# A change to a kernel

A Trainium2 kernel in Tile for eight cores. Each change is traced through the code before it is run; then its result is given, and at the end why.

## The inputs

From the reference program:

~~~python
D_MODEL = 2048
BATCH = 1
SEQ = 512
DEPTH = 1
CHUNK = 64
CONV_WIDTH = D_MODEL
CONV_K = 3
SSM_WIDTH = D_MODEL // 2
SSM_GROUP = 16
SSM_GROUPS = SSM_WIDTH // SSM_GROUP
SSM_STATE = 64
DT_MIN = 0.001
DT_MAX = 0.1
RMS_EPS = 1e-6
_SIZES = (CONV_WIDTH, CONV_WIDTH, CONV_WIDTH, CONV_WIDTH,
          SSM_WIDTH, SSM_WIDTH,
          D_MODEL, D_MODEL)
N_IN = int(sum(_SIZES))
SPLITS = tuple(int(s) for s in np.cumsum(_SIZES)[:-1])
D_MIX = D_MODEL
WIDTH_A = D_MIX // 2
WIDTH_B = D_MIX - WIDTH_A
CHUNK_2 = 128
HEADS_A = 8
DH_A = WIDTH_A // HEADS_A
HEADS_B = 16
DH_B = WIDTH_B // HEADS_B
Q_BLOCK = 128
EPS = 1e-6
SPLIT_SIZES = (WIDTH_A, WIDTH_A, WIDTH_A, WIDTH_B, WIDTH_B, WIDTH_B, WIDTH_B, HEADS_B)
D_IN = sum(SPLIT_SIZES)
_drawn_inputs = setup_float32
def setup_float32(seed=0):
    out = dict(first_inputs(seed))
    for name, value in second_inputs(seed + 1).items():
        if name != "x":
            out[name + "_2"] = value
    return out
def setup_float32(seed=0):
    import zlib
    import numpy as np
    out = dict(_drawn_inputs(seed))
    spreads = {}
    factors = {'norm_g': 5.152,
     'a_re': 64.0,
     'a_im': 64.0,
     'log_dt': 64.0,
     'b_re': 64.0,
     'b_im': 64.0,
     'c_re': 64.0,
     'c_im': 64.0,
     'b_glu': 200.0,
     'b_ada_2': 4.881,
     'ln_v_b_2': 8.0,
     'd_skip': 3.435,
     'w_glu': 4.84,
     'w_out_b': 2.993}
    for name, (base, spread) in spreads.items():
        noise = np.random.default_rng([zlib.crc32(name.encode()), seed]).standard_normal(out[name].shape)
        drawn = base * np.exp(spread * noise) if base else spread * noise
        out[name] = __import__('jax').numpy.asarray(drawn.astype(out[name].dtype))
    for name, factor in factors.items():
        out[name] = (out[name] * factor).astype(out[name].dtype)
    return out
def setup_inputs():
    return {k: jnp.asarray(v).astype(jnp.bfloat16) for k, v in setup_float32(0).items()}
~~~

## The kernel

This version passes the check below. Parts that the changes do not touch are left out, as marked.

~~~python
import math
import numpy as np
import concourse.bass as bass
from concourse import mybir
_AX = ("core_a", "core_b", "hbm")
def input_shard_spec():
    col3 = (None, None, _AX)
    grp = (None, _AX, None)
    return {
        "x": col3, "norm_g": (None, _AX),
        "conv_w": col3, "w_out_a": col3, "w_glu": col3, "w_out_b": col3, "w_o": col3, "w_out_2": col3,
        "a_re": grp, "a_im": grp, "log_dt": (None, _AX),
        "b_re": (None, _AX, None, None), "b_im": (None, _AX, None, None),
        "c_re": (None, _AX, None, None), "c_im": (None, _AX, None, None),
        "d_skip": grp, "b_glu": (None, _AX), "final_g": (_AX,),
        "norm_g_2": (None, _AX), "ln_v_g_2": (None, _AX), "ln_v_b_2": (None, _AX),
        "w_s_2": (None, _AX, None, None), "b_s_2": (None, _AX, None), "b_f_2": (None, _AX),
        "final_g_2": (_AX,),
    }
def kernel(tc, ins, outs):
    nc = tc.nc
    BF, F32 = mybir.dt.bfloat16, mybir.dt.float32
    A = mybir.AluOpType
    ACT = mybir.ActivationFunctionType
    X = mybir.AxisListType.X
    V, S, G, T, SY = nc.vector, nc.scalar, nc.gpsimd, nc.tensor, nc.sync
    out = outs[0]
    GRP = [list(range(8))]
    D, EPS, TWO_PI = 2048, 1e-6, 6.283184
    MAGIC = 12582912.0
# ... lines 31 to 46 left out
    with es:
# ... lines 48 to 52 left out
        paux = es.enter_context(tc.psum_pool(name="paux", bufs=3))
        ET = mybir.EngineType
        es.enter_context(tc.manual_schedule(engines={ET.PE, ET.DVE, ET.Activation, ET.SP, ET.Pool}))
        def acc(shape, dt=F32):
            return pacc.tile(shape, dt, name="acc", tag="acc")
        def aux(shape, dt=F32):
            return paux.tile(shape, dt, name="aux", tag="aux")
        def sb(shape, dt, name, tag=None, bufs=None):
            kw = {}
            if bufs:
                kw["bufs"] = bufs
            return ap_.tile(shape, dt, name=name, tag=tag or name, **kw)
        def table(name):
            S.preload_act_table_set(name)
        xs = sb([128, 4, 256], BF, "xs", tag="xq")
        SY.dma_start(out=xs[:], in_=ins["x"][0].rearrange("(k p) n -> p k n", p=128))
        cb = cp.tile([128, 448], BF, name="cb")
        S.dma_start(out=cb[:, 0:192], in_=cb_d[:, 0:192])
        gcb = cp.tile([128, 2], BF, name="gcb")
        S.dma_start(out=gcb[:], in_=ins["norm_g"][0].rearrange("(b p) -> p b", p=128))
        pid = SY.partition_id()
        def slab(i):
            return wp.tile([128, 16, 258 if i == 5 else 256], BF, name="w", tag="w%d" % i)
        def wcol(src, off, n):
            return src[0, :, bass.ds(pid * n + off, n)].rearrange("(k p) n -> p k n", p=128)
        def wfull(src):
            return src[0].rearrange("(k p) n -> p k n", p=128)
        w_v = slab(0)
        wv_src = ins["w_in"][0, :, bass.ds(pid * 256, 256)].rearrange("(r c p) n -> p r c n", c=2, p=128)
# ... lines 82 to 84 left out
        prow2 = cp.tile([8, 128], BF, name="prow2")
        SY.dma_start(out=prow2[0:4, :], in_=ins["a_re"][0].rearrange("(q a) p -> q (a p)", a=2))
        SY.dma_start(out=prow2[4:8, :], in_=ins["a_im"][0].rearrange("(q a) p -> q (a p)", a=2))
        ldt = cp.tile([4, 2], BF, name="ldt")
        SY.dma_start(out=ldt[:], in_=ins["log_dt"][0].rearrange("(q a) -> q a", a=2))
        prow = cp.tile([64, 128], BF, name="prow")
# ... lines 91 to 98 left out
        cf = cp.tile([128, 580], F32, name="cf")
        epst = cp.tile([128, 2], F32, name="epst")
        uf, blk16, glm, gpm = cf[:, 0:128], cf[:, 128:256], cf[:, 256:384], cf[:, 384:388]
        identf, iota = cf[:, 388:516], cf[:, 516:580]
        epsc = epst[:, 0:1]
        wz = sb([128, 512], BF, "wz", tag="rho")
        V.memset(wz[:], 0.0)
        V.memset(epst[:, 0:1], EPS)
# ... lines 107 to 109 left out
        def warm(n):
            for _ in range(n):
                T.matmul(p_wz[:], lhsT=wz[:, 0:128], rhs=wz[:], start=True, stop=True)
# ... lines 113 to 117 left out
        gcol = cp.tile([128, 2], F32, name="gcol")
# ... lines 119 to 121 left out
        hT = gp_.tile([128, 8, 2, 512], BF, name="hT", tag="gA")
        sxg = gp_.tile([128, 8, 4], F32, name="sxg")
        shg = gp_.tile([128, 8, 2], F32, name="shg")
        ybg = gp_.tile([128, 8, 512], BF, name="ybg")
        yag = gp_.tile([128, 8, 2, 512], BF, name="yag", tag="gB")
        yb2g = gp_.tile([128, 8, 512], BF, name="yb2g")
        def bc(cc, i, dst, src, pat):
            cc.remote_dma_broadcast_einops(dst, src, remote_sem=cc.sems[i], repeat=pat)
            cc.wait_inc(cc.sems[i], 16, acquire=[dst])
        _ctx = es.enter_context(contextlib.ExitStack())
        cc = _ctx.enter_context(tc.collective(replica_groups=GRP, shared_outs=[hT[:], sxg[:], shg[:], ybg[:], yag[:], yb2g[:]], sems=10))
        for c in range(2):
            p_x = aux([128, 4, 128], BF)
            for k in range(4):
                T.transpose(p_x[:, k], xs[:, k, 128 * c:128 * c + 128], identb)
            for hh in range(2):
                o = slice(256 * hh, 256 * hh + 256)
                V.tensor_scalar(hown[:, c, o], p_x[:, 2 * hh:2 * hh + 2].rearrange("p k t -> p (k t)"), gcol[:, c:c + 1], None, A.mult)
                bc(cc, 2 * c + hh, hT[:, :, c, o], hown[:, c, o], "R p t -> S p R t")
                if c + hh == 0:
                    V.tensor_copy(w_v[0:1, 9, 0:1], hown[0:1, 0, 0:1])
                    SY.dma_start(out=wv_dst[:, 4:8, 1], in_=wv_src[:, 4:8, 1])
                    SY.dma_start(out=cb[:, 192:448], in_=cb_d[:, 192:448])
                    bc(cc, 9, sxg[:], ssq[:], "R p k -> S p R k")
            S.copy(xot[:, c], p_x[:].rearrange("p k t -> p (k t)"))
        xotf = xot
        warm(7)
        bre = cp.tile([128, 4, 16], BF, name="bre")
        bim = cp.tile([128, 4, 16], BF, name="bim")
# ... lines 151 to 156 left out
        def gated_slab(i):
            t = slab(i)
            V.tensor_copy(t[0:1, 0, 0:1], hown[0:1, 1, 511:512])
            return t
        w_cg = gated_slab(1)
        for q in range(2):
# ... lines 163 to 171 left out
        cfb = cp.tile([128, 388], BF, name="cfb")
        SY.dma_start(out=cfb[:], in_=cf_d[:, :])
        cld = cp.tile([128, 2, 2, 64], BF, name="cld")
# ... lines 175 to 181 left out
        def load_ad(s):
            t = slab(0) if s == 2 else gated_slab((4, 6)[s])
            SY.dma_start(out=t[:, :, 0:256], in_=wcol(ins["w_ada_2"], 2048 * s, 256))
            w_ad.append(t)
# ... lines 186 to 194 left out
        bad_bc = cp.tile([128, 256], BF, name="bad_bc")
        SY.dma_start(out=bad_bc[:], in_=ins["b_ada_2"][0, bass.ds(pid * 256 + 4096, 256)].unsqueeze(0).partition_broadcast(128))
        fg_bc = cp.tile([128, 256], BF, name="fg_bc")
        SY.dma_start(out=fg_bc[:], in_=ins["final_g"][:].unsqueeze(0).partition_broadcast(128))
        fg2_bc = cp.tile([128, 256], BF, name="fg2_bc")
        SY.dma_start(out=fg2_bc[:], in_=ins["final_g_2"][:].unsqueeze(0).partition_broadcast(128))
        lnb_bc = cp.tile([128, 128], BF, name="lnb_bc")
        SY.dma_start(out=lnb_bc[:], in_=ins["ln_v_b_2"][:, :].partition_broadcast(128))
        bf_bc = cp.tile([128, 2], BF, name="bf_bc")
        SY.dma_start(out=bf_bc[:], in_=ins["b_f_2"][:, :].partition_broadcast(128))
        wsl = cp.tile([128, 128], BF, name="wsl")
        SY.dma_start(out=wsl[:], in_=ins["w_s_2"][0, 0])
        bsr = cp.tile([1, 128], BF, name="bsr")
# ... lines 208 to 224 left out
        def load_late(src, which):
# ... lines 226 to 233 left out
            elif which == "g2":
                late["g2"] = slab(3)
                V.tensor_copy(late["g2"][0:1, 0, 0:1], src)
                for q in range(2):
                    SY.dma_start(out=late["g2"][:, 8 * q:8 * q + 8, 0:128], in_=wcol(ins["w_in_2"], 6144, 128)[:, 8 * q:8 * q + 8])
            else:
                late["w2"] = slab(4)
                V.tensor_copy(late["w2"][0:1, 0, 0:1], src)
                for q in range(2):
                    SY.dma_start(out=late["w2"][:, 8 * q:8 * q + 8, 0:256], in_=wfull(ins["w_out_2"])[:, 8 * q:8 * q + 8])
        def proj(w, coff):
            ps = acc([128, 512])
            for kt in range(16):
                T.matmul(ps[:], lhsT=w[:, kt, coff:coff + 128], rhs=hT[:, kt // 2, kt % 2, :], start=(kt == 0), stop=(kt == 15))
            return ps
        ps_v = [acc([128, 512]) for _ in range(2)]
        def v_piece(c, hh):
            o = slice(256 * hh, 256 * hh + 256)
            for b in range(2):
                for r in range(8):
                    T.matmul(ps_v[b][:, o], lhsT=w_v[:, 2 * r + c, 128 * b:128 * b + 128], rhs=hT[:, r, c, o],
                             start=(r + c + hh == 0), stop=(r + c == 8), skip_group_check=True)
# ... lines 256 to 260 left out
        ldrow = cp.tile([4, 2, 64], BF, name="ldrow")
        V.tensor_copy(ldrow[:], ldt[:].unsqueeze(2).to_broadcast([4, 2, 64]))
        pc = cp.tile([128, 8], F32, name="pc")
# ... lines 264 to 289 left out
        def turns(ap, scr):
            V.tensor_scalar(scr, ap, MAGIC, MAGIC, A.add, A.subtract)
            yield
            V.tensor_tensor(ap, ap, scr, A.subtract)
        def weave(*gens):
            gens = list(gens)
            while gens:
                for g in list(gens):
                    try:
                        next(g)
                    except StopIteration:
                        gens.remove(g)
# ... lines 302 to 322 left out
        def split2(dst, src):
            V.tensor_copy(dst[:, 0], src)
            V.tensor_tensor(dst[:, 1], src, dst[:, 0], A.subtract)
        def bcast_rows(ps, hl, n):
            for k in range(n):
                for w in range(2):
                    T.matmul(ps[:, 128 * k:128 * k + 128], lhsT=hl[:, w, k:k + 1].to_broadcast([128, 128]), rhs=identb,
                             start=(k + w == 0), stop=(w == 1), skip_group_check=True)
        def scales():
            V.tensor_copy(sxs[:, 0], sx[:])
            yield
            V.tensor_tensor(sxs[:, 1], sx[:], sxs[:, 0], A.subtract)
            yield
# ... lines 336 to 359 left out
        v_piece(1, 1)
        rho = sb([128, 4, 2, 64], F32, "rho")
        G.tensor_copy(rho[:].rearrange("p g r n -> p g (r n)"), mag[:, 8, :].unsqueeze(2).to_broadcast([128, 4, 128]))
        G.memset(rho[:, :, :, 0:1], 0.0)
        er = sb([128, 9, 4], F32, "er")
        ei = sb([128, 9, 4], F32, "ei")
# ... lines 366 to 382 left out
        V.tensor_tensor(qi[:], qi[:], den[:], A.mult)
        b4 = lambda t: t.unsqueeze(2).to_broadcast([128, 4, 16])
        brr = sb([128, 4, 16], F32, "brr")
        bri = sb([128, 4, 16], F32, "bri")
# ... lines 387 to 392 left out
        V.tensor_tensor(brr[:], brr[:], s64[:, 1], A.subtract)
        e8 = lambda t: t[:, 0:8, :].unsqueeze(3).to_broadcast([128, 8, 4, 16])
        b8 = lambda t: t[:].unsqueeze(1).to_broadcast([128, 8, 4, 16])
        ba1 = sb([128, 8, 4, 16], F32, "ba1", tag="t4a")
        ba2 = sb([128, 8, 4, 16], F32, "ba2", tag="t4b")
# ... lines 398 to 407 left out
        for ri, src in ((0, ba1[:]), (1, bap[:, 0])):
            for a in range(2):
                sl = slice(64 * a, 64 * a + 64)
                S.copy(baz[sl, :, ri, :, a, :], src[sl])
        bazf = baz[:].rearrange("p t r g a c -> p t r (g a c)")
        sinn = trg[:, 0, 36:292].rearrange("p (g n) -> p g n", g=4)
# ... lines 414 to 422 left out
        qc = cp.tile([128, 34], F32, name="qc")
# ... lines 424 to 427 left out
        V.tensor_scalar(bgh[:], qc[:, 33:34], 0.5, None, A.mult)
        cwc = lambda k, b: cwh[:, 2 * k + b:2 * k + b + 1]
        for b in range(2):
            S.activation(cn[:, b], cv[:, b, 0:512], ACT.Copy, scale=cwc(0, b))
        cnd = sb([128, 16], F32, "cnd")
        S.activation(cnd[:], qc[:, 0:16], ACT.Tanh, scale=0.5)
        def conv(b):
            V.scalar_tensor_tensor(cn[:, b], cv[:, b, 1:513], cwc(1, b), cn[:, b], A.mult, A.add)
            V.scalar_tensor_tensor(cn[:, b], cv[:, b, 2:514], cwc(2, b), cn[:, b], A.mult, A.add)
            G.tensor_tensor(cn[:, b], cn[:, b], rx[:], A.mult)
# ... lines 438 to 447 left out
        for ri in range(2):
# ... lines 449 to 451 left out
            if ri == 0:
                V.tensor_copy(bt[:, ri], p_bt[:])
            else:
                S.copy(bt[:, ri], p_bt[:])
        ctb = sb([128, 2, 128], BF, "ctb")
# ... lines 457 to 468 left out
        for ri in range(2):
            for j in range(8):
                for g in range(4):
                    gs = slice(32 * g, 32 * g + 32)
                    T.matmul(p_v[g][:, ri], lhsT=bt[gs, ri, 7 - j], rhs=ut[gs, :, j], start=(ri + j == 0), stop=(j == 7),
                             skip_group_check=True, tile_position=(32 * g, 0))
        ctm = sb([128, 2, 128], F32, "ctm")
        G.tensor_tensor(ctm[:], ctb[:], glm.unsqueeze(1).to_broadcast([128, 2, 128]), A.mult)
        cow = sb([128, 2, 4, 16], F32, "cow")
        ctv = ctm[:].rearrange("p r (g a c) -> p r g a c", g=4, a=2)
        G.tensor_tensor(cow[:], ctv[:, :, :, 0], ctv[:, :, :, 1], A.add)
        cmx = sb([128, 4, 2, 8, 2, 16], BF, "cmx")
        co = lambda ri: cow[:, ri].unsqueeze(2).to_broadcast([128, 4, 8, 16])
        e9 = lambda t: t[:, 1:9, :].rearrange("p j g -> p g j").unsqueeze(3).to_broadcast([128, 4, 8, 16])
        c1s = []
        for ri, (i1, i2, op) in enumerate(((0, 1, A.add), (1, 0, A.subtract))):
# ... lines 485 to 489 left out
            c1s.append(c1)
        sv = sb([128, 4, 2, 64], F32, "sv")
        s2 = sb([128, 4, 2, 64], F32, "s2", tag="hown")
        for g in range(4):
            V.tensor_tensor(sv[:, g], p_v[g][:], cosn[:, g].unsqueeze(1).to_broadcast([128, 2, 64]), A.mult)
            V.tensor_tensor(s2[:, g, 0], p_v[g][:, 1], sinn[:, g], A.mult)
            V.tensor_tensor(s2[:, g, 1], p_v[g][:, 0], sinn[:, g], A.mult)
        V.tensor_tensor(sv[:, :, 0], sv[:, :, 0], s2[:, :, 0], A.add)
        V.tensor_tensor(sv[:, :, 1], sv[:, :, 1], s2[:, :, 1], A.subtract)
        ss = sb([128, 4, 2, 64], F32, "ss", tag="ang")
        fl = lambda t: t[:].rearrange("p g r n -> p (g r n)")
        V.tensor_tensor_scan(fl(ss), fl(rho), fl(sv), 0.0, A.mult, A.add)
        kl = sb([128, 8, 128], BF, "kl")
        dg0 = sb([128, 128], F32, "dg0", tag="shb")
        for hh in range(2):
            p_k = aux([128, 4, 128])
            for t in range(4):
                for ri in range(2):
                    T.matmul(p_k[:, t], lhsT=bazf[:, 4 * hh + t, ri], rhs=ctb[:, ri], start=(ri == 0), stop=(ri == 1))
            S.copy(kl[:, 4 * hh:4 * hh + 4], p_k[:])
        G.tensor_scalar(dg0[:], identf, qc[:, 32:33], None, A.mult)
        G.tensor_tensor(kl[:], kl[:], blk16.unsqueeze(1).to_broadcast([128, 8, 128]), A.mult)
        G.tensor_tensor(kl[:, 0], kl[:, 0], dg0[:], A.add)
        for ri in range(2):
            for a in range(2):
                S.activation(cmx[:, :, ri, :, a, :], c1s[ri][:], ACT.Copy, scale=glm[:, 16 * a:16 * a + 1])
        p_m = aux([128, 6])
        def ada_mv(s):
            for b in range(2):
                for kt in range(16):
                    T.matmul(p_m[:, 2 * s + b:2 * s + b + 1], lhsT=w_ad[s][:, kt, 128 * b:128 * b + 128], rhs=cndb[:, kt:kt + 1],
                             start=(kt == 0), stop=(kt == 15), skip_group_check=True)
        for b in range(2):
            ps = proj(w_bg, 128 * b)
            ada_mv(b)
            if b == 0:
                V.tensor_tensor(sv[:], ss[:], cosn.unsqueeze(2).to_broadcast([128, 4, 2, 64]), A.mult)
                V.tensor_tensor(s2[:, :, 0], ss[:, :, 1], sinn, A.mult)
                V.tensor_tensor(s2[:, :, 1], ss[:, :, 0], sinn, A.mult)
                V.tensor_tensor(sp[:, :, 0, 1:64], sv[:, :, 0, 0:63], s2[:, :, 0, 0:63], A.subtract)
                V.tensor_tensor(sp[:, :, 1, 1:64], sv[:, :, 1, 0:63], s2[:, :, 1, 0:63], A.add)
            V.tensor_tensor(cn[:, b], ps[:], cn[:, b], A.mult)
        V.scalar_tensor_tensor(zbs[:], zth[:], 1.0, zr[:], A.add, A.mult)
        md = sb([128, 4], F32, "md")
        V.tensor_tensor(md[:], p_m[:, 0:4], qc[:, 20:24], A.add)
        bc(cc, 8, shg[:], md[:, 0:2], "R p b -> S p R b")
        coef = sb([128, 2], F32, "coef")
        V.tensor_scalar(coef[:], md[:, 2:4], 1.0, None, A.add)
# ... lines 538 to 540 left out
        for t in range(8):
            T.matmul(p_y[:, :, t:8], lhsT=kl[:, t], rhs=ut[:, :, 0:8 - t], start=(t == 0), stop=False, skip_group_check=True)
        def za(b):
            ps = proj(w_za, 128 * b)
            zt = sb([128, 512], BF, "zt", tag="sgz", bufs=2)
            zr = sb([128, 512], F32, "zr", tag=("zr1", "zr0")[b])
            V.tensor_tensor(zr[:], ps[:], rx[:], A.mult)
            S.activation(zt[:], zr[:], ACT.Tanh, scale=0.5)
            zp = sb([128, 512], BF, "zp", tag=("yb2", "sgl")[b])
            V.scalar_tensor_tensor(zp[:], zt[:], 1.0, zr[:], A.add, A.mult)
            V.tensor_tensor(ya[:, b], zp[:], cn[:, b], A.mult)
            bc(cc, 4 + b, yag[:, :, b], ya[:, b], "R p t -> S p R t")
        za(0)
        ada_mv(2)
        ghl = sb([128, 2, 2], BF, "ghl")
        split2(ghl, p_m[:, 4:6])
        for g in range(4):
            for j in range(8):
                for ri in range(2):
                    T.matmul(p_y[32 * g:32 * g + 32, :, j], lhsT=cmx[:, g, ri, j].rearrange("p a c -> p (a c)"), rhs=sp[:, g, ri],
                             start=False, stop=(ri == 1 and j == 7), skip_group_check=True, tile_position=(0, 32 * g))
        yb = sb([128, 512], BF, "yb")
        table("gelu_apprx_tanh_and_others")
        S.activation(yb[:], p_y[:].rearrange("p n j -> p (n j)"), ACT.Gelu_apprx_tanh)
        bc(cc, 6, ybg[:], yb[:], "R p t -> S p R t")
        za(1)
        p_g = aux([128, 256])
# ... lines 568 to 572 left out
        def sgate(dst, w, b):
            ps = proj(w, 128 * b)
            zr = sb([128, 512], F32, "zr", tag=("zr1", "zr0")[b])
            V.tensor_tensor(zr[:], ps[:], rx[:], A.mult)
            S.activation(dst[:, b], zr[:], ACT.Tanh, scale=0.5)
# ... lines 578 to 583 left out
        ps = acc([128, 512])
# ... lines 585 to 590 left out
        V.scalar_tensor_tensor(yb2[:], sgl[:], 0.25, zbs[:], A.mult, A.mult)
        bc(cc, 7, yb2g[:], yb2[:], "R p t -> S p R t")
        p_b = aux([128, 128])
        T.matmul(p_b[:], lhsT=lnb_bc[:], rhs=wt[:], start=True, stop=False)
# ... lines 595 to 602 left out
        mg = gp_.tile([128, 2, 2, 8, 256], BF, name="mg", tag="gA")
        h2g = gp_.tile([128, 2, 2, 8, 258], BF, name="h2g")
        stg = gp_.tile([128, 2, 8, 4], F32, name="stg")
        cc = _ctx.enter_context(tc.collective(replica_groups=GRP, shared_outs=[mg[:], h2g[:], stg[:]], sems=10))
        mo = sb([128, 2, 2, 256], BF, "mo", tag="t4b")
        for h in range(2):
# ... lines 609 to 627 left out
            for b in range(2):
                V.scalar_tensor_tensor(m12s[b][:, 1], sgb[:, b, tk], 1.0, pbs[b][:], A.add, A.mult)
                V.tensor_tensor(mo[:, h, b], m12s[b][:, 0], m12s[b][:, 1], A.add)
                bc(cc, 2 * h + b, mg[:, h, b], mo[:, h, b], "R p t -> S p R t")
        load_late(mo[0:1, 1, 1, 0:1], "g")
        FB = ((w_qk, 0), (w_qk, 128), (late["ug"], 0), (late["ug"], 128))
# ... lines 634 to 641 left out
        def shift_a():
            p_s = aux([128, 4])
            for i, o in enumerate((0, 130)):
                for kt in range(16):
                    T.matmul(p_s[:, i:i + 1], lhsT=w_nv[:, kt, o:o + 128], rhs=sht[:, kt:kt + 1], start=(kt == 0), stop=(kt == 15))
            for kt in range(16):
                T.matmul(p_s[:, 2:4], lhsT=sht[:, kt:kt + 1].to_broadcast([128, 128]), rhs=w_nv[:, kt, 128:130], start=(kt == 0), stop=(kt == 15))
            split2(shl, p_s[:, 0:2])
            V.tensor_tensor(shb[:, 128:130], p_s[:, 2:4], bf_bc[:], A.add)
        def shift_b():
            p_sh = aux([128, 256])
            bcast_rows(p_sh, shl, 2)
            S.copy(shb[:, 0:128], p_sh[:, 0:128])
            S.copy(shb[:, 130:258], p_sh[:, 128:256])
        x1 = [sb([128, 512], BF, "x1", tag=("zr0", "zr1")[b]) for b in range(2)]
        h2o = sb([128, 2, 2, 256], BF, "h2o", tag="kl")
        sqs = [sb([128, 2, 2, 256], BF, "sq", tag=("sv", "ang")[h]) for h in range(2)]
        def w_o(h, b):
            tk = slice(256 * h, 256 * h + 256)
            ps = acc([128, 256])
            for k in range(2):
                for r in range(8):
                    T.matmul(ps[:], lhsT=w_wo[:, 2 * r + k, 128 * b:128 * b + 128], rhs=mg[:, h, k, r],
                             start=(r + k == 0), stop=(r + k == 8))
            V.scalar_tensor_tensor(x1[b][:, tk], ps[:], 0.5, xotf[:, b, tk], A.mult, A.add)
            V.tensor_scalar(h2o[:, h, b], x1[b][:, tk], coef[:, b:b + 1], None, A.mult)
            bc(cc, 4 + 2 * h + b, h2g[:, h, b, :, 0:256], h2o[:, h, b], "R p t -> S p R t")
            S.activation(sqs[h][:, 0, b], x1[b][:, tk], ACT.Square)
            S.activation(sqs[h][:, 1, b], x1[b][:, tk], ACT.Square, scale=qc[:, 16 + b:17 + b])
        def w_o_stats(h):
            p_st = aux([128, 4])
            for t in range(2):
                for q in range(2):
                    for b in range(2):
                        T.matmul(p_st[:, 2 * t + q:2 * t + q + 1], lhsT=sqs[h][:, q, b, 128 * t:128 * t + 128], rhs=onesb[:, 0:1],
                                 start=(b == 0), stop=(b == 1))
            sto = sb([128, 4], F32, "sto", bufs=2)
            V.tensor_copy(sto[:], p_st[:])
            bc(cc, 8 + h, stg[:, h], sto[:], "R p s -> S p R s")
        w_o(0, 0)
        w_o(0, 1)
        load_late(h2o[0:1, 0, 1, 0:1], "g2")
        FB = FB + ((late["g2"], 0),)
        shift_a()
        w_o(1, 0)
        shift_b()
        w_o_stats(0)
        w_o(1, 1)
        load_late(h2o[0:1, 1, 1, 0:1], "w2")
        w_w2 = late["w2"]
        rs1 = sb([128, 2, 2, 2], F32, "rs1")
        rb = sb([128, 512], F32, "rb", tag="rx")
        vn = sb([128, 4, 128], BF, "vn", tag="yb")
        qz = sb([128, 2, 512], BF, "qz", tag="ya")
        V.memset(qz[64:128, 0], 0.0)
        V.memset(qz[0:64, 1], 0.0)
        kt_ = sb([128, 512], BF, "kt_", tag="cn")
        nf = sb([128, 2, 512], F32, "nf", tag="baz")
        x1n = sb([128, 4, 256], F32, "x1n", tag="cmx")
        I32 = mybir.dt.int32
        def rsq(x, shape, E, n=3):
            y = sb(shape, F32, "rsy", bufs=2)
            u = sb(shape, F32, "rsu", bufs=2)
            E.tensor_scalar(y[:].bitcast(I32), x.bitcast(I32), -0.5, float(0x5F3759DF), A.mult, A.add)
            yield
            for it in range(n):
                E.tensor_tensor(u[:], y[:], y[:], A.mult)
                yield
                if E is V:
                    V.scalar_tensor_tensor(u[:], u[:], -0.5, x, A.mult, A.mult)
                    yield
                    V.scalar_tensor_tensor(x if it == n - 1 else y[:], u[:], 1.5, y[:], A.add, A.mult)
                    yield
                else:
                    E.tensor_tensor(u[:], u[:], x, A.mult)
                    E.tensor_scalar(u[:], u[:], -0.5, 1.5, A.mult, A.add)
                    E.tensor_tensor(x if it == n - 1 else y[:], u[:], y[:], A.mult)
        R1 = lambda tb: rs1[:, tb // 2, tb % 2, 0:1]
        RR = lambda tb: rs1[:, tb // 2, tb % 2, 1:2]
        dgs = {}
        def stats(h):
            st = sb([128, 2, 2], F32, "st", bufs=2)
            V.tensor_reduce(st[:].rearrange("p t s -> p (t s)"), stg[:, h].rearrange("p r s -> p s r"), X, A.add)
            yield
            q = rs1[:, h]
            V.tensor_scalar(q[:, :, 0], st[:, :, 0], 1.0 / D, EPS, A.mult, A.add)
            yield
            V.tensor_scalar(q[:, :, 1], st[:, :, 1], 1.0 / D, None, A.mult)
            yield
            V.scalar_tensor_tensor(q[:, :, 1], q[:, :, 0], EPS, q[:, :, 1], A.mult, A.add)
            yield
            yield from rsq(q, [128, 2, 2], V)
            dg = sb([128, 2, 2], BF, "dg", bufs=2)
            V.tensor_copy(dg[:, 0], q[:, :, 1])
            yield
            V.tensor_tensor(dg[:, 1], q[:, :, 1], dg[:, 0], A.subtract)
            dgs[h] = dg
        def stats2(h):
            p_r = aux([128, 256])
            bcast_rows(p_r, dgs[h], 2)
            S.copy(rb[:, 256 * h:256 * h + 256], p_r[:])
        lst = [sb([128, 2, 2], F32, "lst", bufs=2) for _ in range(2)]
        gvs = [sb([128, 2, 128], F32, "gv_", tag=("vs", "cv")[h]) for h in range(2)]
        tvs = [sb([128, 2, 130], F32, "tv", bufs=2) for h in range(2)]
        def nv_mm(h, t):
            ps = acc([128, 258])
            for k in range(2):
                for r in range(8):
                    T.matmul(ps[:], lhsT=h2g[:, h, k, r, 128 * t:128 * t + 128], rhs=w_nv[:, 2 * r + k],
                             start=(r + k == 0), stop=(r + k == 8))
            return ps
        def nv_ev(h, t, ps):
            tb = 2 * h + t
            tv, gv_ = tvs[h], gvs[h]
            V.scalar_tensor_tensor(tv[:, t], ps[:, 0:130], RR(tb), shb[:, 0:130], A.mult, A.add)
            V.scalar_tensor_tensor(vn[:, tb], ps[:, 130:258], RR(tb), shb[:, 130:258], A.mult, A.add)
            S.activation(gv_[:, t], tv[:, t, 0:128], ACT.Gelu, accum_out=lst[h][:, t, 0:1])
            sj = sb([128, 128], BF, "sj", tag="ctb")
            S.activation(sj[:], gv_[:, t], ACT.Square, accum_out=lst[h][:, t, 1:2])
            if t == 1:
                bc(cc, h, lng[:, h], lst[h][:].rearrange("p t s -> p (t s)"), "R p s -> S p R s")
        def fm_mm(h, i, mid=None):
            w, o = FB[i]
            n = 256 if h else 257
            ps = acc([128, n])
            for k in range(2):
                if k and mid:
                    mid()
                for r in range(8):
                    T.matmul(ps[:], lhsT=w[:, 2 * r + k, o:o + 128], rhs=h2g[:, h, k, r, 0:n], start=(r + k == 0), stop=(r + k == 8))
            if h == 0:
                V.tensor_copy(bfm[:, i:i + 1], ps[:, 256:257])
                if i == 0:
                    V.tensor_scalar(bfm[:, 5:6], ps[:, 256:257], -0.125, None, A.mult)
                if i > 2:
                    V.tensor_scalar(bfh[:, i:i + 1], ps[:, 256:257], 0.5, None, A.mult)
            return ps
        def fm_t(h, i, ps):
            t = sb([128, 256], F32, "fmt", tag=("ut", "sp", "sgl")[i % 3])
            V.tensor_tensor(t[:], ps[:, 0:256], rb[:, 256 * h:256 * h + 256], A.mult)
            return t
        def q_ev(h, ps):
            t = fm_t(h, 0, ps)
            for hd in range(2):
                hs = slice(64 * hd, 64 * hd + 64)
                S.activation(qz[hs, hd, 256 * h:256 * h + 256], t[hs], ACT.Identity, scale=-0.125, bias=bfm[hs, 5:6])
        def k_ev(h, ps):
            t = fm_t(h, 1, ps)
            S.activation(kt_[:, 256 * h:256 * h + 256], t[:], ACT.Identity, bias=bfm[:, 1:2])
        quads = [sb([128, 4, 256], F32, "quad", tag=("um", "xq")[h]) for h in range(2)]
        yos = [sb([128, 2, 256], BF, "yo", tag=("yb2", "zbs")[h]) for h in range(2)]
        def u_ev(h, ps):
            t = fm_t(h, 2, ps)
            S.activation(quads[h][:, 0], t[:], ACT.Gelu, bias=bfm[:, 2:3])
        def ga1(h, ps):
            t = fm_t(h, 3, ps)
            S.activation(quads[h][:, 1], t[:], ACT.Tanh, scale=0.5, bias=bfh[:, 3:4])
            return t
        def ga2(h, t):
            qd = quads[h]
            V.tensor_scalar(qd[:, 2], t[:], bfm[:, 3:4], None, A.add)
            V.scalar_tensor_tensor(qd[:, 2], qd[:, 1], 1.0, qd[:, 2], A.add, A.mult)
            V.tensor_tensor(qd[:, 0], qd[:, 0], qd[:, 2], A.mult)
        def gb1(h, ps):
            qd = quads[h]
            t = fm_t(h, 4, ps)
            S.activation(qd[:, 1], t[:], ACT.Tanh, scale=0.5, bias=bfh[:, 4:5])
            return t
        def gb2(h, t, mid=None):
            qd = quads[h]
            V.tensor_scalar(qd[:, 3], t[:], bfm[:, 4:5], None, A.add)
            if mid:
                mid()
            V.scalar_tensor_tensor(qd[:, 3], qd[:, 1], 1.0, qd[:, 3], A.add, A.mult)
        def sg1(h, i, ps):
            w = quads[h][:, i - 1]
            t = fm_t(h, i, ps)
            V.tensor_scalar(w, t[:], bfm[:, i:i + 1], -40.0, A.add, A.max)
            S.activation(w, w, ACT.Exp, scale=-1.0)
            S.activation(w, w, ACT.Ln, bias=epst[:, 1:2])
            S.activation(w, w, ACT.Exp, scale=-1.0)
            return t
        def sg2(h, i, t):
            qd = quads[h]
            V.scalar_tensor_tensor(qd[:, i - 1], t[:], bfm[:, i:i + 1], qd[:, i - 1], A.add, A.mult)
            if i == 3:
                V.scalar_tensor_tensor(qd[:, 0], qd[:, 0], 2.0, qd[:, 2], A.mult, A.mult)
        mns, vls, mus, mxs = {}, {}, {}, {}
        def forget_a(h):
            zf = tvs[h][:, :, 128:130]
            mn = sb([128, 2, 2], F32, "mn", bufs=2)
            V.scalar_tensor_tensor(mn[:], zf, -1.0, zf, A.mult, A.min)
            S.activation(mn[:], mn[:], ACT.Exp)
            S.activation(mn[:], mn[:], ACT.Ln, bias=epst[:, 1:2])
            V.tensor_scalar(zf, zf, 0.0, None, A.min)
            mns[h] = mn
        def forget_m(h):
            zf, mn = tvs[h][:, :, 128:130], mns[h]
            V.tensor_tensor(mn[:], zf, mn[:], A.subtract)
            mh = sb([128, 2, 2, 2], BF, "mh", bufs=2)
            V.tensor_copy(mh[:, 0], mn[:])
            V.tensor_tensor(mh[:, 1], mn[:], mh[:, 0], A.subtract)
            mns[h] = mh
        def forget_b(h):
            mh = mns[h]
            p_f = aux([128, 2, 2, 128])
            for t in range(2):
                for hd in range(2):
                    for w in range(2):
                        T.matmul(p_f[:, t, hd], lhsT=mh[:, w, t, hd:hd + 1].to_broadcast([128, 128]), rhs=cfb[:, 0:128],
                                 start=(w == 0), stop=(w == 1))
            for t in range(2):
                a0 = 256 * h + 128 * t
                if a0 == 0:
                    S.copy(nf[:, :, 0:128], p_f[:, 0])
                    continue
                for hd in range(2):
                    S.activation(nf[:, hd, a0:a0 + 128], p_f[:, t, hd], ACT.Identity, bias=nf[:, hd, a0 - 1:a0])
        def sgu(h, E):
            ls = sb([128, 2, 2], F32, "ls", bufs=2)
            V.tensor_reduce(ls[:].rearrange("p t s -> p (t s)"), lng[:, h].rearrange("p r s -> p s r"), X, A.add)
            yield
            mu = sb([128, 2], F32, "mu", bufs=2)
            E.tensor_scalar(mu[:], ls[:, :, 0], 1.0 / 1024, None, A.mult)
            yield
            vr = sb([128, 2], F32, "vr", bufs=2)
            E.tensor_tensor(vr[:], mu[:], mu[:], A.mult)
            yield
            E.tensor_scalar(ls[:, :, 1], ls[:, :, 1], 1.0 / 1024, None, A.mult)
            E.tensor_tensor(vr[:], ls[:, :, 1], vr[:], A.subtract)
            yield
            E.tensor_scalar(vr[:], vr[:], 0.0, EPS, A.max, A.add)
            yield
            yield from rsq(vr[:], [128, 2], E)
            mus[h] = (mu, vr)
        def sgu_v(h):
            mu, vr = mus[h]
            vls[h] = []
            for t in range(2):
                vl = sb([128, 128], BF, "vl", bufs=2)
                V.tensor_scalar(vl[:], gvs[h][:, t], mu[:, t:t + 1], vr[:, t:t + 1], A.subtract, A.mult)
                vls[h].append(vl)
        def sgu2(h):
            ps = aux([128, 256])
            for t in range(2):
                T.matmul(ps[:, 128 * t:128 * t + 128], lhsT=vls[h][t][:], rhs=wt[:], start=True, stop=True)
            mx_ = sb([128, 2, 128], F32, "mx_")
            V.scalar_tensor_tensor(mx_[:], ps[:].rearrange("p (t c) -> p t c", t=2), lg5[:],
                                   btl[:].unsqueeze(1).to_broadcast([128, 2, 128]), A.mult, A.add)
            mxs[h] = mx_
        def sgu3(h):
            mx_ = mxs[h]
            V.tensor_tensor(yos[h][:, 0], mx_[:].rearrange("p t c -> p (t c)"), quads[h][:, 0], A.mult)
            bc(cc, 2 + 2 * h, yg[:, h, 0], yos[h][:, 0], "R p t -> S p R t")
        prs, sms, ons = {}, {}, {}
        def att_l(qb):
            K = 128 * (qb + 1)
            prs[qb] = sb([128, 2, 512], BF, "pr", tag=("t4a", "hown")[qb % 2])
            sms[qb] = sb([128, 4], F32, "sm", bufs=2)
            for hd in range(2):
                hs = slice(64 * hd, 64 * hd + 64)
                ps = acc([128, 512])
                T.matmul(ps[:, 0:K], lhsT=qz[:, hd, 128 * qb:128 * qb + 128], rhs=kt_[:, 0:K], start=True, stop=False, skip_group_check=True)
                T.matmul(ps[:, K - 128:K], lhsT=identb, rhs=cmask, start=False, stop=True, skip_group_check=True)
                lg = sb([128, 512], F32, "lg", tag=("ang", "trg")[hd])
                mx = sms[qb][:, hd:hd + 1]
                sm = sms[qb][:, 2 + hd:3 + hd]
                V.tensor_tensor_reduce(lg[:, 0:K], ps[:, 0:K], nf[:, hd, 0:K], 1.0, 3.0e38, A.add, A.min, mx)
                S.activation(prs[qb][:, hd, 0:K], lg[:, 0:K], ACT.Exp, scale=-1.0, bias=mx, accum_out=sm)
        ptl = {}
        def att_t(qb):
            ptl[qb] = []
            V.reciprocal(sms[qb][:, 2:4], sms[qb][:, 2:4])
            for hd in range(2):
                pt = aux([128, 4, 128], BF)
                for kb in range(qb + 1):
                    T.transpose(pt[:, kb], prs[qb][:, hd, 128 * kb:128 * kb + 128], identb)
                pts = sb([128, 4, 128], BF, "pts", tag=("kl", "rho")[hd])
                (S.copy if hd and qb > 2 else V.tensor_copy)(pts[:, 0:qb + 1], pt[:, 0:qb + 1])
                ptl[qb].append(pts)
        def att_v(qb):
            on = sb([128, 128], BF, "on", bufs=2)
            po = aux([128, 128])
            for hd in range(2):
                hs = slice(64 * hd, 64 * hd + 64)
                for kb in range(qb + 1):
                    T.matmul(po[:, hs], lhsT=ptl[qb][hd][:, kb], rhs=vn[:, kb, hs], start=(kb == 0), stop=(kb == qb))
            V.scalar_tensor_tensor(on[:].rearrange("p (h d) -> p h d", h=2), po[:].rearrange("p (h d) -> p h d", h=2), 0.5 if qb < 2 else 1.0,
                                   sms[qb][:, 2:4].unsqueeze(2).to_broadcast([128, 2, 64]), A.mult, A.mult)
            ons[qb] = on
        def att_f(qb):
            h, t = qb // 2, qb % 2
            o = slice(128 * t, 128 * t + 128)
            p_o = aux([128, 128], BF)
            T.transpose(p_o[:], ons[qb][:], identb)
            V.tensor_tensor(yos[h][:, 1, o], p_o[:], quads[h][:, 3, o], A.mult)
            bc(cc, (3, 14, 5, 15)[qb], yg[:, h, 1, :, o], yos[h][:, 1, o], "R p t -> S p R t")
        pfin = {}
        def w2(tb, a, lo=0, hi=8):
            h, t = tb // 2, tb % 2
            first = tb not in pfin
            if first:
                pfin[tb] = acc([128, 256])
            for r in range(lo, hi):
                T.matmul(pfin[tb][:], lhsT=yg[:, h, a, r, 128 * t:128 * t + 128], rhs=w_w2[:, 8 * a + r, 0:256],
                         start=(a == 0 and r == 0), stop=(a == 1 and r == 7))
        def run(g):
            for _ in g:
                pass
        pays, sos, oos = {}, {}, {}
        def final_a(tb):
            ps = pfin[tb]
            x2 = sb([128, 256], F32, "x2", tag="sgz", bufs=2)
            V.tensor_tensor(x2[:], ps[:], x1n[:, tb], A.add)
            pay = sb([128, 256], BF, "pay", bufs=2)
            sj2 = sb([128, 256], BF, "sj2", tag="ctb")
            ps2 = sb([128, 1], F32, "ps2", bufs=2)
            S.activation(sj2[:], x2[:], ACT.Square, accum_out=ps2[:])
            V.tensor_tensor(pay[:], x2[:], fg2_bc[:], A.mult)
            pays[tb] = (pay, ps2)
        def final_b(tb):
            pay, ps2 = pays[tb]
            bc(cc, 10 + tb, osg[:, tb], ps2[:], "R p c -> S p (R c)")
            bc(cc, 6 + tb, og[:, tb], pay[:], "R p c -> S p R c")
        def final(tb):
            final_a(tb)
            final_b(tb)
        def out_scale(tb):
            so = sb([128, 1], F32, "so", bufs=2)
            V.tensor_reduce(so[:], osg[:, tb], X, A.add)
            S.activation(so[:], so[:], ACT.Ln, scale=1.0 / D, bias=epsc)
            S.activation(so[:], so[:], ACT.Exp, scale=-0.5)
            sos[tb] = so
        def out_part(tb, q, E, n=4):
            if tb not in oos:
                oos[tb] = sb([128, 8, 256], BF, "oo", tag=("um", "bt", "xq", "baz")[tb])
            oo, so = oos[tb], sos[tb]
            sl = slice(n * q, n * q + n)
            if E is V:
                V.tensor_scalar(oo[:, sl], og[:, tb, sl], so[:], None, A.mult)
            else:
                S.activation(oo[:, sl], og[:, tb, sl], ACT.Copy, scale=so[:])
            SY.dma_start(out=out[0, 128 * tb:128 * tb + 128, 256 * n * q:256 * n * (q + 1)],
                         in_=oo[:, sl].rearrange("p r c -> p (r c)"))
        def gate_w2(i):
            G.tensor_tensor(w_w2[:, 2 * i:2 * i + 2, 0:256], w_w2[:, 2 * i:2 * i + 2, 0:256],
                            gate[:].unsqueeze(1).to_broadcast([128, 2, 256]), A.mult)
        def resid(tb):
            p_xn = aux([128, 256], BF)
            for b in range(2):
                T.transpose(p_xn[:, 128 * b:128 * b + 128], x1[b][:, 128 * tb:128 * tb + 128], identb)
            V.scalar_tensor_tensor(x1n[:, tb], p_xn[:], R1(tb), fg_bc[:], A.mult, A.mult)
        table("gelu_and_others")
        run(stats(0))
        ps0 = nv_mm(0, 0)
        w_o_stats(1)
        _ctx.close()
        yg = gp_.tile([128, 2, 2, 8, 256], BF, name="yg", tag="gB")
        og = gp_.tile([128, 4, 8, 256], BF, name="og", tag="gA")
        osg = gp_.tile([128, 4, 8], F32, name="osg")
        lng = gp_.tile([128, 2, 8, 4], F32, name="lng")
        cc = _ctx.enter_context(tc.collective(replica_groups=GRP, shared_outs=[yg[:], og[:], osg[:], lng[:]], sems=16))
        nv_ev(0, 0, ps0)
        nv_ev(0, 1, nv_mm(0, 1))
        psu = fm_mm(0, 2)
        stats2(0)
        u_ev(0, psu)
        table("natural_log_exp_and_others")
        forget_a(0)
        table("exp_and_others")
        psq = fm_mm(0, 0)
        gate_w2(0)
        gate_w2(1)
        forget_m(0)
        q_ev(0, psq)
        psk = fm_mm(0, 1)
        k_ev(0, psk)
        weave(stats(1), sgu(0, V))
        sgu_v(0)
        for i in range(2, 8):
            gate_w2(i)
        psa = fm_mm(0, 3)
        forget_b(0)
        ga2(0, ga1(0, psa))
        psb = fm_mm(0, 4)
        stats2(1)
        att_l(0)
        gb2(0, gb1(0, psb))
        psn = nv_mm(1, 0)
        sgu2(0)
        sgu3(0)
        att_l(1)
        psn1 = nv_mm(1, 1)
        att_t(0)
        table("gelu_and_others")
        nv_ev(1, 0, psn)
        psu = fm_mm(1, 2)
        nv_ev(1, 1, psn1)
        att_v(0)
        att_t(1)
        u_ev(1, psu)
        table("natural_log_exp_and_others")
        forget_a(1)
        psq = fm_mm(1, 0)
        att_f(0)
        run(sgu(1, G))
        att_v(1)
        q_ev(1, psq)
        forget_m(1)
        psk = fm_mm(1, 1)
        att_f(1)
        k_ev(1, psk)
        forget_b(1)
        resid(0)
        resid(1)
        w2(0, 0)
        w2(0, 1)
        final(0)
        att_l(3)
        att_l(2)
        sgu_v(1)
        psa = fm_mm(1, 3)
        ta_ = sg1(1, 3, psa)
        sgu2(1)
        att_t(3)
        out_scale(0)
        sg2(1, 3, ta_)
        sgu3(1)
        psb = fm_mm(1, 4)
        out_part(0, 0, S)
        att_t(2)
        att_v(3)
        tb_ = sg1(1, 4, psb)
        w2(1, 0)
        att_v(2)
        sg2(1, 4, tb_)
        att_f(3)
        out_part(0, 1, S)
        w2(1, 1, 0, 4)
        att_f(2)
        w2(1, 1, 4, 8)
        final(1)
        resid(3)
        resid(2)
        w2(3, 0)
        w2(2, 0)
        w2(3, 1)
        out_scale(1)
        out_part(1, 0, V)
        out_part(1, 1, V)
        final(3)
        w2(2, 1)
        final(2)
        out_scale(3)
        out_part(3, 0, V)
        out_part(3, 1, V)
        out_scale(2)
        for q in range(4):
            out_part(2, q, V, 2)
        _ctx.close()
~~~

## The check

Each version is built for the chip and then run in the instruction-level simulator with its race detector on. The run must end, and the outputs must be finite and agree with the reference within bounds. A version can fail by a data race, a semaphore race, a deadlock, NaN or inf, wrong values, a read of memory that it has not written, or a refusal by the build. The simulator fills memory that was never written with NaN and refuses most reads of bytes that still belong to an earlier tile. Tile gives a tile its slot at its first write; tiles of one tag take their slots in the order in which the code first writes them, while other ready work may be reordered; a deadlock over slots is found when the kernel is built.

## Change 1, to the kernel above

~~~diff
--- before.py
+++ after.py
@@ -813,19 +813,15 @@
             if mid:
                 mid()
             V.scalar_tensor_tensor(qd[:, 3], qd[:, 1], 1.0, qd[:, 3], A.add, A.mult)
-        def sg1(h, i, ps):
+        def sg1(h, i, t):
             w = quads[h][:, i - 1]
-            t = fm_t(h, i, ps)
             V.tensor_scalar(w, t[:], bfm[:, i:i + 1], -40.0, A.add, A.max)
             S.activation(w, w, ACT.Exp, scale=-1.0)
             S.activation(w, w, ACT.Ln, bias=epst[:, 1:2])
             S.activation(w, w, ACT.Exp, scale=-1.0)
-            return t
         def sg2(h, i, t):
             qd = quads[h]
             V.scalar_tensor_tensor(qd[:, i - 1], t[:], bfm[:, i:i + 1], qd[:, i - 1], A.add, A.mult)
-            if i == 3:
-                V.scalar_tensor_tensor(qd[:, 0], qd[:, 0], 2.0, qd[:, 2], A.mult, A.mult)
         mns, vls, mus, mxs = {}, {}, {}, {}
         def forget_a(h):
             zf = tvs[h][:, :, 128:130]
@@ -893,6 +889,11 @@
             mx_ = mxs[h]
             V.tensor_tensor(yos[h][:, 0], mx_[:].rearrange("p t c -> p (t c)"), quads[h][:, 0], A.mult)
             bc(cc, 2 + 2 * h, yg[:, h, 0], yos[h][:, 0], "R p t -> S p R t")
+        def sgu_u(h):
+            V.tensor_tensor(quads[h][:, 0], mxs[h][:].rearrange("p t c -> p (t c)"), quads[h][:, 0], A.mult)
+        def sgu_y(h):
+            V.scalar_tensor_tensor(yos[h][:, 0], quads[h][:, 0], 2.0, quads[h][:, 2], A.mult, A.mult)
+            bc(cc, 2 + 2 * h, yg[:, h, 0], yos[h][:, 0], "R p t -> S p R t")
         prs, sms, ons = {}, {}, {}
         def att_l(qb):
             K = 128 * (qb + 1)
@@ -916,7 +917,7 @@
                 pt = aux([128, 4, 128], BF)
                 for kb in range(qb + 1):
                     T.transpose(pt[:, kb], prs[qb][:, hd, 128 * kb:128 * kb + 128], identb)
-                pts = sb([128, 4, 128], BF, "pts", tag=("kl", "rho")[hd])
+                pts = sb([128, 4, 128], BF, "pts", tag=(("ctm", "sv") if qb == 2 else ("kl", "rho"))[hd])
                 (S.copy if hd and qb > 2 else V.tensor_copy)(pts[:, 0:qb + 1], pt[:, 0:qb + 1])
                 ptl[qb].append(pts)
         def att_v(qb):
@@ -936,15 +937,16 @@
             T.transpose(p_o[:], ons[qb][:], identb)
             V.tensor_tensor(yos[h][:, 1, o], p_o[:], quads[h][:, 3, o], A.mult)
             bc(cc, (3, 14, 5, 15)[qb], yg[:, h, 1, :, o], yos[h][:, 1, o], "R p t -> S p R t")
-        pfin = {}
+        pfin, nmm = {}, {}
         def w2(tb, a, lo=0, hi=8):
             h, t = tb // 2, tb % 2
-            first = tb not in pfin
-            if first:
+            if tb not in pfin:
                 pfin[tb] = acc([128, 256])
+                nmm[tb] = 0
             for r in range(lo, hi):
                 T.matmul(pfin[tb][:], lhsT=yg[:, h, a, r, 128 * t:128 * t + 128], rhs=w_w2[:, 8 * a + r, 0:256],
-                         start=(a == 0 and r == 0), stop=(a == 1 and r == 7))
+                         start=(nmm[tb] == 0), stop=(nmm[tb] == 15))
+                nmm[tb] += 1
         def run(g):
             for _ in g:
                 pass
@@ -977,8 +979,8 @@
                 oos[tb] = sb([128, 8, 256], BF, "oo", tag=("um", "bt", "xq", "baz")[tb])
             oo, so = oos[tb], sos[tb]
             sl = slice(n * q, n * q + n)
-            if E is V:
-                V.tensor_scalar(oo[:, sl], og[:, tb, sl], so[:], None, A.mult)
+            if E is not S:
+                E.tensor_scalar(oo[:, sl], og[:, tb, sl], so[:], None, A.mult)
             else:
                 S.activation(oo[:, sl], og[:, tb, sl], ACT.Copy, scale=so[:])
             SY.dma_start(out=out[0, 128 * tb:128 * tb + 128, 256 * n * q:256 * n * (q + 1)],
@@ -1059,38 +1061,40 @@
         final(0)
         att_l(3)
         att_l(2)
+        psb = fm_mm(1, 4)
+        tb_ = fm_t(1, 4, psb)
+        att_t(3)
+        sg1(1, 4, tb_)
         sgu_v(1)
-        psa = fm_mm(1, 3)
-        ta_ = sg1(1, 3, psa)
+        out_scale(0)
+        out_part(0, 0, G)
+        psa = fm_mm(1, 3, lambda: att_t(2))
+        ta_ = fm_t(1, 3, psa)
         sgu2(1)
-        att_t(3)
-        out_scale(0)
+        sg2(1, 4, tb_)
+        sg1(1, 3, ta_)
+        att_v(3)
+        att_v(2)
+        sgu_u(1)
+        w2(1, 0, 0, 4)
+        att_f(3)
+        att_f(2)
         sg2(1, 3, ta_)
-        sgu3(1)
-        psb = fm_mm(1, 4)
-        out_part(0, 0, S)
-        att_t(2)
-        att_v(3)
-        tb_ = sg1(1, 4, psb)
-        w2(1, 0)
-        att_v(2)
-        sg2(1, 4, tb_)
-        att_f(3)
+        sgu_y(1)
+        w2(1, 0, 4, 8)
         out_part(0, 1, S)
-        w2(1, 1, 0, 4)
-        att_f(2)
-        w2(1, 1, 4, 8)
+        w2(1, 1)
         final(1)
         resid(3)
         resid(2)
+        w2(3, 1)
+        w2(2, 1)
         w2(3, 0)
-        w2(2, 0)
-        w2(3, 1)
         out_scale(1)
         out_part(1, 0, V)
         out_part(1, 1, V)
         final(3)
-        w2(2, 1)
+        w2(2, 0)
         final(2)
         out_scale(3)
         out_part(3, 0, V)
~~~

### Trace

1. The diff, in order.
- `sg1` takes a ready `t` and returns nothing; `sg2` loses its `i == 3` multiply into `qd[:, 0]`.
- `sgu_u` and `sgu_y` are new. They touch `quads[h][:, 0]`, `mxs[h]`, `quads[h][:, 2]`, `yos[h][:, 0]` and semaphore `2 + 2 * h`.
- `att_t(2)` puts its `pts` under tags `ctm` and `sv`.
- `w2` takes start and stop from a counter `nmm`.
- `out_part` admits G.
- The tail is reordered: `fm_mm(1, 4)` before `fm_mm(1, 3)`, `att_t(2)` inside `fm_mm(1, 3)`, attention sends before `sgu_y`, and `w2(3, 1)`, `w2(2, 1)` before `w2(3, 0)`, `w2(2, 0)`.

2. `sg1`: does every caller match the new signature? The calls are `sg1(1, 4, tb_)` and `sg1(1, 3, ta_)`. Both arguments come from `fm_t`, which returns `t`, so nothing uses the lost return value. `fm_t(1, 4, psb)` takes tag `("ut", "sp", "sgl")[1]` = `sp`, and `fm_t(1, 3, psa)` takes `ut`. The last tiles there were those of `k_ev(1, psk)` and `q_ev(1, psq)`, whose readers are ACT instructions earlier in code. `tb_` and `ta_` live together under different tags, and each is last read by its own `sg2`. No slot waits on a later reader.

3. Does the algebra of the product hold? Before: qd0 = u·2·qd2, then yo = mx·qd0. After: `sgu_u` gives qd0 = mx·u, and `sgu_y` gives (qd0·2)·qd2. `sg2(1, 3, ta_)` stands between them and finishes qd2 = (t+b)·sigmoid before `sgu_y` reads it. `mxs[1]` is set by `sgu2(1)` earlier. `quads[1][:, 0]` was written by `u_ev(1, psu)`. The in-place write has the same address and shape for input and output, an elementwise form, so there is no shifted overlap. Only rounding differs.

4. Is semaphore 4 raised twice? `sgu3(1)` is gone from the tail and `sgu_y(1)` calls `bc(cc, 2 + 2 * h, ...)` = 4 once. The others are 0, 1 for `lng`, 2 for `sgu3(0)`, 3, 14, 5, 15 for `att_f`, 6 to 9 and 10 to 13 for the finals. That is sixteen distinct indices against `sems=16`, each used once. The destination `yg[:, 1, 0]` is disjoint from `yg[:, 1, 1, :, o]`, so the changed send order overlaps nothing.

5. New tags: do they fit and are they free? `pts` is 4·128·2 = 1024 bytes. `ctm` was 2·128·4 = 1024 bytes, and `sv` was 4·2·64·4 = 2048 bytes. Neither pool slot grows. `ctm`'s printed readers end at the `cow` add on G. `sv` passed on to `sqs[0]`, last read by `w_o_stats(0)`. Both ends lie far before `att_t(2)`. `(S.copy if hd and qb > 2 else V.tensor_copy)` gives V for both heads of qb 2. The write covers `0:3`, and `att_v(2)` reads kb 0, 1, 2, so nothing unwritten is read. Blocks 3 stay unread.

6. Does `att_t(2)` inside `fm_mm(1, 3, ...)` disturb the open group? `if k and mid` fires once, at k = 1, after eight matmuls. Its transposes write `aux` tiles and the group is in an `acc` tile. The Trainium skill's page on PSUM says a transpose clears the bits of its own bank; two live tiles never share a bank. The group's flags are `start` at r+k = 0 and `stop` at r+k = 8. With k = 0 the sum is 8 never, since r ends at 7; with k = 1, r = 7 it is 8. It closes correctly.

7. Can the three `aux` slots close a cycle? First writes in PE order: pt3a, pt3b, pt2a, pt2b, ps (`sgu2`), po3, po2, p_o3, p_o2, p_xn for 3, p_xn for 2.
- pt2b needs pt3a released: a V copy in `att_t(3)`, before it.
- ps needs pt3b: `S.copy`, which on ACT stands after the Exps of `att_l(2)` and before `sg1(1, 4, tb_)`.
- po3 and po2 need pt2a and pt2b: V copies into `ctm` and `sv`, which wait on no later reader.
- p_o3 needs ps, read by V for `mx_`, ahead of the `att_v` evacuations.
- p_o2 needs po3, read by V in `att_v(3)`.
Each releasing instruction has only earlier code behind it. No cycle.

8. The `acc` tag: order is pfin[0], two for `att_l(3)`, two for `att_l(2)`, psb, psa, pfin[1], pfin[3], pfin[2]. The bufs of `pacc` is in a left-out line. psb and psa are read by `fm_t` on V at once after their matmuls. In the tail three pfin tiles at most are alive; pfin[1] is consumed by `final_a(1)` before pfin[3] opens, leaving pfin[3] and pfin[2] open together. The code before also opened pfin[3] and pfin[2] together. No added live tile.

9. The counter in `w2`. tb 0: `w2(0, 0)` counts 0 to 7, `w2(0, 1)` 8 to 15. tb 1: 0–3, 4–7, 8–15, stop at 15. tb 3: `w2(3, 1)` begins with a = 1, r = 0 at count 0, so it starts there; `w2(3, 0)` ends at 15. tb 2 is alike. The old condition `a == 0 and r == 0` would have restarted the sum, and the counter removes that. Sixteen products each, over weights `8 * a + r` still paired with their `yg` half.

10. Are the `yg` reads covered? `w2(1, ...)` has h = 0, so it reads `yg[:, 0, ...]`, sent by `sgu3(0)`, `att_f(0)` and `att_f(1)`. `w2(3, 1)` needs semaphore 15 and `w2(2, 1)` semaphore 5; `att_f(3)` and `att_f(2)` both precede. `w2(3, 0)` and `w2(2, 0)` need semaphore 4, sent by `sgu_y(1)`. Each wait is `acquire=[dst]` on the very destination.

11. `out_part(0, 0, G)`: legal? `og`, `so` and `oo` lie in SBUF, so the skill's rule that GpSimd cannot touch PSUM is kept. A pointer scalar on G already appears in `G.tensor_scalar(dg0[:], identf, qc[:, 32:33], ...)`. The tile `oo` takes tag `um` from `quads[0]`: 8·256·2 = 4096 bytes against 4·256·4 = 4096. Its last readers are `sgu3(0)` and `att_f(1)`, both earlier. G writes `oo[:, 0:4]` and later S writes `oo[:, 4:8]`, which are disjoint. `so` is written by ACT and read by G, an ordinary dependence Tile carries.

12. Could G or V stall across cores? G waits for `og[:, 0]` and V for `osg[:, 0]`, from every core's `final(0)`. That call stands before `out_scale(0)` and this G instruction on all cores, and depends on nothing after them. If sends were queued on G, those of `final(0)` would still precede. No cross-core cycle. `so` has two slots: the tile of `out_scale(3)` follows both uses of the first.

13. `att_v(3)` and `att_v(2)` both precede `att_f`. `on` has `bufs=2`, and the earlier two were read by `att_f(0)` and `att_f(1)`. `sms[3]` and `sms[2]` also hold two slots, each with its own reciprocal before its `att_v`. `quads[1][:, 3]` is finished by `sg2(1, 4, tb_)` before either `att_f` reads it. ACT's Exp and Ln run in the table already used by `att_l` and `forget_a(1)`.

14. Weighing: no fault was found. The riskiest new access is the first write of `w2(3, 1)` into pfin[3] before the a = 0 half, closed by `start=(nmm[tb] == 0)`; next is the borrowed `sv` slot, closed by `w_o_stats(0)` being its last reader. What remains uncertain is left-out lines that might use `ctm` or `sv`. The forecast is a pass.

Verdict before the run: it passes the check (chance of passing: 88 in 100).

### Result

The version passed the check.

## Why change 1 passed

A near version deadlocked:

~~~text
concourse.bass_interp.DeadlockException: Deadlock detected!
Tile aux_2139 (needed by I-2140, InstMatmult from kernel.py::929) is waiting for a slot of tag 'aux' (without tag= or offset=, a tile's tag is its name) of pool 'paux' (bufs=3); all of that tag's slots are held by aux_2106, aux_2112, aux_2128.
Tile pts_2110 (needed by I-2111, InstTensorCopy from kernel.py::921) is waiting for a slot of tag 'kl' of pool 'act' (bufs=1); all of that tag's slots are held by pts_2072.
If the tiles on a line above must be live at the same time, raise bufs= for their tag or give some of them another tag.
[cut]
~~~

From that version to this one:

~~~diff
--- before.py
+++ after.py
@@ -918,5 +918,5 @@
                 for kb in range(qb + 1):
                     T.transpose(pt[:, kb], prs[qb][:, hd, 128 * kb:128 * kb + 128], identb)
-                pts = sb([128, 4, 128], BF, "pts", tag=("kl", "rho")[hd])
+                pts = sb([128, 4, 128], BF, "pts", tag=(("ctm", "sv") if qb == 2 else ("kl", "rho"))[hd])
                 (S.copy if hd and qb > 2 else V.tensor_copy)(pts[:, 0:qb + 1], pt[:, 0:qb + 1])
                 ptl[qb].append(pts)
~~~

The risky place is `att_t(2)`, which runs before `att_v(3)`, as it did in the first kernel, and now also before `sgu2(1)`.

In the near version its first `pts` took tag `kl`, and the message gives `act` one slot there, held by `pts_2072`. By code order that is the `kl` tile of `att_t(3)`, freed only when `att_v(3)` has read it. `aux_2139`, needed by a matmul, is by order likely `po` of `att_v(3)`. The three `paux` slots are held by `aux_2106`, `aux_2112` and `aux_2128`, likely the two `pt` of `att_t(2)` and `ps` of `sgu2(1)`. The copy into `pts_2110` must empty the first, and DVE is under `manual_schedule`, so the later copy and the `mx_` evacuation wait behind it. That closes the circle.

The passing line `("ctm", "sv") if qb == 2` breaks it. `ctm` was last read, among printed lines, by the `cow` add, and `sv` by `w_o_stats(0)`, both long before. The V copies run and free `aux` slots for `po`.

In the first kernel `att_t(2)` also reused `kl`, but `sgu2(1)` preceded `att_t(3)`, so `po` of `att_v(3)` could take the slot emptied by `S.copy`.

The rule is in the message and code: a tile's first write waits for a free slot of its tag.

On a chip. No chip run of this version is shown, and a pass in the simulator leaves that open.

The trace in hindsight. The forecast was right. Step 7 decided it: "V copies into `ctm` and `sv`, which wait on no later reader", with the reuse order of three `aux` slots recounted correctly. Step 5 supplies the free tags.



Step 8 left the bufs of `pacc` open and step 14 left possible unseen users of `ctm` or `sv` open; the build that passed settles both for slots. Step 12 is conditional on where sends are queued, which no printed line shows.

To carry over. When a transpose's evacuation moves ahead of the consumer of the previous tile of its single-slot tag, follow the circle from that tag through the PSUM slots to the consumer's own output tile; check which other PSUM tile now comes between them.
